# A change to a kernel

A Trainium2 kernel in Tile. Each change is traced through the code before it is run; then its result is given, and at the end why.

## The inputs

From the reference program:

~~~python
D_MODEL = 1024
BATCH = 1
SEQ = 512
DEPTH = 1
HEAD_DIM = 64
N_HEADS = D_MODEL // HEAD_DIM
ML_HEADS = N_HEADS // 4
FOX_HEADS = (N_HEADS - ML_HEADS) // 2
MOBA_HEADS = N_HEADS - ML_HEADS - FOX_HEADS
FOX_W = FOX_HEADS * HEAD_DIM
ML_W = ML_HEADS * HEAD_DIM
MOBA_W = MOBA_HEADS * HEAD_DIM
Q_BLOCK = 128
ML_CHUNK = 64
ML_CONV = 4
MOBA_BLOCK = 256
MOBA_TOPK = 3
ALIBI_MAX = 8.0
D_FF = ((8 * D_MODEL // 3 + 255) // 256) * 256
EPS = 1e-6
SPLIT_SIZES = (FOX_W, FOX_W, FOX_W, FOX_HEADS,
               ML_W, ML_W, ML_W, ML_HEADS, ML_HEADS, ML_W,
               MOBA_W, MOBA_W, MOBA_W)
IN_COLS = sum(SPLIT_SIZES)
kernel_name = 'hybrid_fox_mlstm_moba_block'
_drawn_inputs = setup_inputs
def setup_inputs(seed: int = 0) -> dict:
    key = jax.random.key(seed)
    ks = jax.random.split(key, 22)
    n = jax.random.normal
    f32 = jnp.float32
    return {
        'x': n(ks[0], (BATCH, SEQ, D_MODEL), f32),
        'c': n(ks[1], (BATCH, D_MODEL), f32),
        'w_ada': n(ks[2], (DEPTH, D_MODEL, 6 * D_MODEL), f32) * (0.5 * D_MODEL ** -0.5),
        'b_ada': n(ks[3], (DEPTH, 6 * D_MODEL), f32) * 0.01,
        'norm1_g': 1.0 + 0.02 * n(ks[4], (DEPTH, D_MODEL), f32),
        'norm2_g': 1.0 + 0.02 * n(ks[5], (DEPTH, D_MODEL), f32),
        'w_in': n(ks[6], (DEPTH, D_MODEL, IN_COLS), f32) * D_MODEL ** -0.5,
        'fox_f_bias': 2.0 + 0.1 * n(ks[7], (DEPTH, FOX_HEADS), f32),
        'fox_q_g': 1.0 + 0.02 * n(ks[8], (DEPTH, HEAD_DIM), f32),
        'fox_k_g': 1.0 + 0.02 * n(ks[9], (DEPTH, HEAD_DIM), f32),
        'ml_conv_w': n(ks[10], (DEPTH, ML_CONV, 2 * ML_W), f32) * ML_CONV ** -0.5,
        'ml_conv_b': 0.01 * n(ks[11], (DEPTH, 2 * ML_W), f32),
        'ml_i_bias': 0.1 * n(ks[12], (DEPTH, ML_HEADS), f32),
        'ml_f_bias': 3.0 + 0.1 * n(ks[13], (DEPTH, ML_HEADS), f32),
        'ml_h_g': 1.0 + 0.02 * n(ks[14], (DEPTH, ML_W), f32),
        'moba_q_g': 1.0 + 0.02 * n(ks[15], (DEPTH, HEAD_DIM), f32),
        'moba_k_g': 1.0 + 0.02 * n(ks[16], (DEPTH, HEAD_DIM), f32),
        'w_out': n(ks[17], (DEPTH, D_MODEL, D_MODEL), f32) * D_MODEL ** -0.5,
        'w_gate_up': n(ks[18], (DEPTH, D_MODEL, 2 * D_FF), f32) * D_MODEL ** -0.5,
        'w_down': n(ks[19], (DEPTH, D_FF, D_MODEL), f32) * D_FF ** -0.5,
    }
def setup_inputs(seed=0):
    import zlib
    import numpy as np
    out = dict(_drawn_inputs(seed))
    spreads = {}
    factors = {'b_ada': 5.728,
     'norm1_g': 8.0,
     'norm2_g': 8.0,
     'fox_f_bias': 8.0,
     'fox_q_g': 8.0,
     'fox_k_g': 8.0,
     'ml_conv_b': 64.0,
     'ml_i_bias': 64.0,
     'ml_f_bias': 8.0,
     'ml_h_g': 51.671,
     'moba_q_g': 8.0,
     'moba_k_g': 8.0}
    for name, (base, spread) in spreads.items():
        noise = np.random.default_rng([zlib.crc32(name.encode()), seed]).standard_normal(out[name].shape)
        drawn = base * np.exp(spread * noise) if base else spread * noise
        out[name] = __import__('jax').numpy.asarray(drawn.astype(out[name].dtype))
    for name, factor in factors.items():
        out[name] = (out[name] * factor).astype(out[name].dtype)
    return out
~~~

## The kernel

This version passes the check below.

~~~python
from contextlib import ExitStack
import concourse.bass as bass
import concourse.tile as tile
from concourse import mybir
from concourse.masks import make_identity
from concourse._compat import with_exitstack
F32 = mybir.dt.float32
F32R = mybir.dt.float32r
I32 = mybir.dt.int32
AF = mybir.ActivationFunctionType
ALU = mybir.AluOpType
AX = mybir.AxisListType
PSUM = bass.MemoryType.PSUM
P = 128
SEQ = 512
NT = SEQ // P
D = 1024
NK = D // P
DFF = 2816
NJ = DFF // P
EPS = 1e-6
NPRM = 88
NS = 4
WB = 6
WS = 4
SHK = 6
PRE = 4
FIRST = 12.5
RATE = 1.1
POST = 58
PREP = 4
LAG = 2
ADA0 = 6
OKT = (0, 1, 2, 5, 3, 4)
PTB = 2
SB = 4
BIG = 1e30
SQD = 1
WLG = 2
HFD = ()
ORD = "LWXCST"
OW = 0
OX = 0
OC = 2
OT = 3
FQ, FK, FV, FF = 0, 384, 768, 1152
MQK, MV, MO = 1158, 1670, 1934
BQ, BK, BV = 2190, 2574, 2958
@with_exitstack
def hybrid_block_kernel(
    ctx: ExitStack,
    tc: tile.TileContext,
    x, c, w_ada, b_ada, w_in, ml_h_g, w_out, w_gate_up, w_down, prm, gate_b, alibi, out,
    dbg=None,
):
    nc = tc.nc
    V, S, G, TE, SY = nc.vector, nc.scalar, nc.gpsimd, nc.tensor, nc.sync
    dbg = dbg or {}
    def dump(key, src):
        if key in dbg:
            SY.dma_start(dbg[key], src)
    cp = ctx.enter_context(tc.tile_pool(name="cp", bufs=1))
    ps = ctx.enter_context(tc.tile_pool(name="ps", bufs=1, space=PSUM))
    PSB = {"g": 4, "s": 2, "t": 2}
    def bank(tag, name):
        return ps.tile([P, 512], F32, tag=tag, name=name, bufs=PSB[tag])
    def f32(ap):
        return ap.bitcast(F32)
    ident = cp.tile([P, P], F32, name="ident")
    make_identity(nc, ident)
    ones = cp.tile([P, P], F32, name="ones")
    G.memset(ones, 1.0)
    tri = cp.tile([P, P], F32, name="tri")
    G.memset(tri, 1.0)
    G.affine_select(out=tri, in_=tri, pattern=[[1, P]], compare_op=ALU.is_ge,
                    fill=0.0, base=0, channel_multiplier=-1)
    mask = cp.tile([P, 512], F32, name="mask")
    G.memset(mask, 0.0)
    G.affine_select(out=mask[:, 384:512], in_=mask[:, 384:512], pattern=[[-1, P]],
                    compare_op=ALU.is_ge, fill=BIG, base=0, channel_multiplier=1)
    maskT = cp.tile([P, P], F32, name="maskT")
    G.memset(maskT, 0.0)
    G.affine_select(out=maskT, in_=maskT, pattern=[[1, P]], compare_op=ALU.is_ge,
                    fill=BIG, base=0, channel_multiplier=-1)
    cT = cp.tile([P, 8], F32, name="cT")
    SY.dma_start(cT, c[0].rearrange("(p k) -> p k", k=8))
    prmT = cp.tile([P, NPRM], F32, name="prmT")
    SY.dma_start(prmT, prm)
    gbias = cp.tile([P, 14], F32, name="gbias")
    SY.dma_start(gbias, gate_b.partition_broadcast(P))
    cs = cp.tile([P, 8], F32, name="cs")
    S.activation(cs, cT, AF.Silu)
    b1sc = cp.tile([P, 2, 8], F32, name="b1sc")
    V.tensor_scalar(b1sc[:, 0, :], prmT[:, 8:16], 1.0, None, op0=ALU.add)
    V.tensor_scalar(b1sc[:, 1, :], prmT[:, 32:40], 1.0, None, op0=ALU.add)
    gq8 = cp.tile([P, 2], F32, name="gq8")
    V.tensor_scalar(gq8[:, 0:1], prmT[:, 84:85], -0.125, None, op0=ALU.mult)
    V.tensor_scalar(gq8[:, 1:2], prmT[:, 86:87], -0.125, None, op0=ALU.mult)
    w_ada_v = w_ada[0].rearrange("(p k) n -> p k n", k=8)
    tiny = ctx.enter_context(tc.tile_pool(name="tiny", bufs=2))
    def rsqrt_(y, v, tag):
        shp = list(v.shape)
        sh = tiny.tile(shp, I32, tag=tag + "s", name=tag + "s")
        a = tiny.tile(shp, F32, tag=tag + "a", name=tag + "a")
        b = tiny.tile(shp, F32, tag=tag + "b", name=tag + "b")
        V.tensor_scalar(sh, v.bitcast(I32), 1, None, op0=ALU.logical_shift_right)
        V.tensor_scalar(y.bitcast(I32), sh, -1.0, float(0x5F3759DF), op0=ALU.mult, op1=ALU.add)
        for _ in range(3):
            V.scalar_tensor_tensor(a, y, -0.5, v, op0=ALU.mult, op1=ALU.mult)
            V.tensor_tensor(b, a, y, op=ALU.mult)
            V.scalar_tensor_tensor(y, b, 1.5, y, op0=ALU.add, op1=ALU.mult)
    def mm3(o, ah, al, wh, wl, start, stop):
        TE.matmul(o, ah, wh, start=start, stop=False)
        TE.matmul(o, ah, wl, start=False, stop=False)
        TE.matmul(o, al, wh, start=False, stop=stop)
    g1b = cp.tile([P, D], F32, name="g1b")
    mod2 = cp.tile([P, 2, 8], F32, name="mod2")
    actp = ctx.enter_context(tc.tile_pool(name="actp", bufs=1))
    st = ExitStack()
    def act_tile(name, dt=F32R):
        return actp.tile([P, 512], dt, tag="act", name=name, bufs=26)
    def act_pair(name):
        return act_tile(name + "h"), act_tile(name + "l")
    hnT = [act_pair(f"hn{k}") for k in range(NK)]
    yT = [None] * NK
    qkz = [act_tile(f"qkz{m}", F32) for m in range(4)]
    adp = ctx.enter_context(tc.tile_pool(name="adp", bufs=2))
    wp = ctx.enter_context(tc.tile_pool(name="wp", bufs=WB))
    def wload(src, n, name, lo=None):
        s_ = wp.tile([P, 512], F32, tag="ws", name=name + "s", bufs=WS)
        for a, o in (src if isinstance(src, list) else [(src, 0)]):
            if len(a.shape) == 3:
                w_ = a.shape[1] * a.shape[2]
                SY.dma_start(s_[:, o:o + w_].rearrange("p (a b) -> p a b", a=a.shape[1]), a)
            else:
                SY.dma_start(s_[:, o:o + a.shape[-1]], a)
        h_ = wp.tile([P, 512], F32R, tag="wh", name=name + "h")
        S.activation(h_[:, :n], s_[:, :n], AF.Copy)
        l_ = wp.tile([P, 512], F32R, tag="wl", name=name + "l")
        (lo or V).tensor_tensor(l_[:, :n], s_[:, :n], f32(h_[:, :n]), op=ALU.subtract)
        return h_, l_
    with ExitStack() as s0:
        xp = s0.enter_context(tc.tile_pool(name="xp", bufs=1))
        ap_ = s0.enter_context(tc.tile_pool(name="ap", bufs=2))
        xt = []
        ss = cp.tile([P, NT], F32, name="ss")
        v1 = cp.tile([P, NT], F32, name="v1")
        rs = cp.tile([P, NT], F32, name="rs")
        for t in range(NT):
            xx = xp.tile([P, D], F32, name=f"x{t}")
            SY.dma_start(xx, x[0, t * P:(t + 1) * P, :])
            xt.append(xx)
        for th in (slice(0, 2), slice(2, 4)):
            t0, t1 = th.start, th.start + 1
            sq = [ap_.tile([P, D], F32, tag=f"sq{i}", name=f"sq{t0 + i}", bufs=1) for i in range(2)]
            S.activation(sq[0], xt[t0], AF.Square, accum_out=ss[:, t0:t0 + 1])
            if SQD:
                V.tensor_tensor_reduce(out=sq[1], in0=xt[t1], in1=xt[t1], op0=ALU.mult, op1=ALU.add,
                                       scale=1.0, scalar=0.0, accum_out=ss[:, t1:t1 + 1])
            else:
                S.activation(sq[1], xt[t1], AF.Square, accum_out=ss[:, t1:t1 + 1])
            V.tensor_scalar(v1[:, th], ss[:, th], 1.0 / D, EPS, op0=ALU.mult, op1=ALU.add)
            rsqrt_(rs[:, th], v1[:, th], "n4")
            V.tensor_scalar(xt[t0], xt[t0], rs[:, t0:t1], None, op0=ALU.mult)
            S.activation(xt[t1], xt[t1], AF.Copy, scale=rs[:, t1:t1 + 1])
        gT = [bank("g", f"gT{m}") for m in range(4)]
        box = {}
        def st_load(kc):
            asc = ap_.tile([P, 8, P], F32, tag="asc", name=f"asc{kc}", bufs=4)
            SY.dma_start(asc, w_ada_v[:, :, D + kc * P:D + kc * P + P])
            ash = ap_.tile([P, 8, P], F32, tag="ash", name=f"ash{kc}", bufs=4)
            SY.dma_start(ash, w_ada_v[:, :, kc * P:kc * P + P])
            box["a", kc] = asc, ash
        def st_sum(kc):
            asc, ash = box["a", kc]
            a1 = ap_.tile([P, P], F32, tag="a1", name=f"a1{kc}")
            a2 = ap_.tile([P, P], F32, tag="a2", name=f"a2{kc}")
            V.tensor_scalar(a1, asc[:, 0, :], cs[:, 0:1], None, op0=ALU.mult)
            S.activation(a2, ash[:, 0, :], AF.Copy, scale=cs[:, 0:1])
            for k in range(1, 8):
                V.scalar_tensor_tensor(a1, asc[:, k, :], cs[:, k:k + 1], a1, op0=ALU.mult, op1=ALU.add)
                if k < SHK:
                    S.activation(ash[:, k, :], ash[:, k, :], AF.Copy, scale=cs[:, k:k + 1])
                    G.tensor_tensor(a2, a2, ash[:, k, :], op=ALU.add)
            box["s", kc] = a1, a2
        def st_w(kc):
            box["w", kc] = wload(w_in[0, kc * P:(kc + 1) * P, MQK:MQK + 512], 512, f"w0{kc}",
                                 G if kc % 4 < WLG else V)
        def st_px(kc):
            px = bank("s", f"px{kc}")
            for t in range(NT):
                TE.transpose(px[:, t * P:(t + 1) * P], xt[t][:, kc * P:(kc + 1) * P], ident)
            box["px", kc] = px
        def st_mod(kc):
            asc, ash = box["a", kc]
            a1, a2 = box["s", kc]
            pc = bank("t", f"pc{kc}")
            for k in range(SHK, 8):
                TE.matmul(pc[:, 1:2], ash[:, k, :], cs[:, k:k + 1], start=k == SHK, stop=False)
            TE.matmul(pc[:, 1:2], a2, ones[:, 0:1], start=SHK == 8, stop=True)
            TE.matmul(pc[:, 0:1], a1, ones[:, 0:1], start=True, stop=True)
            m1 = ap_.tile([P, 2], F32, tag="m1", name=f"m1{kc}")
            V.scalar_tensor_tensor(m1[:, 0:1], pc[:, 0:1], b1sc[:, 0, kc:kc + 1],
                                   prmT[:, 48 + kc:49 + kc], op0=ALU.add, op1=ALU.mult)
            V.tensor_tensor(m1[:, 1:2], pc[:, 1:2], prmT[:, kc:kc + 1], op=ALU.add)
            px = box["px", kc]
            hf = ap_.tile([P, 512], F32, tag="hf", name=f"hf{kc}", bufs=2)
            if kc % 8 in HFD:
                V.tensor_scalar(hf, px, m1[:, 0:1], m1[:, 1:2], op0=ALU.mult, op1=ALU.add)
            else:
                S.activation(hf, px, AF.Identity, scale=m1[:, 0:1], bias=m1[:, 1:2])
            hh, hl = hnT[kc]
            S.activation(hh, hf, AF.Copy)
            V.tensor_tensor(hl, hf, f32(hh), op=ALU.subtract)
        def st_T(kc):
            hh, hl = hnT[kc]
            wh, wl = box["w", kc]
            for part in ((wh, hh), (wl, hh), (wh, hl)):
                for m in range(4):
                    ms = slice(m * P, (m + 1) * P)
                    TE.matmul(gT[m], part[0][:, ms], part[1], start=kc == 0 and part[0] is wh and part[1] is hh,
                              stop=kc == NK - 1 and part[1] is hl)
        stages = {"L": (st_load, 0), "S": (st_sum, 0), "W": (st_w, OW), "X": (st_px, OX),
                  "C": (st_mod, OC), "T": (st_T, OT)}
        for i in range(NK + 4):
            for ch in ORD:
                f, off = stages[ch]
                if 0 <= i - off < NK:
                    f(i - off)
        for m in range(4):
            w3 = prmT[:, 76 + m:77 + m]
            cb = prmT[:, 80 + m:81 + m]
            gs_ = ap_.tile([P, 512], F32, tag="gs", name=f"gs{m}", bufs=4)
            if m % 2:
                V.tensor_copy(gs_, gT[m])
            else:
                S.activation(gs_, gT[m], AF.Copy)
            cy = ap_.tile([P, 512], F32, tag="cy", name=f"cy{m}", bufs=4)
            S.activation(cy, gs_, AF.Identity, scale=w3, bias=cb)
            for d in (1, 2, 3):
                wt = prmT[:, 64 + 4 * (3 - d) + m:65 + 4 * (3 - d) + m]
                V.scalar_tensor_tensor(cy[:, d:512], gs_[:, 0:512 - d], wt, cy[:, d:512],
                                       op0=ALU.mult, op1=ALU.add)
            S.activation(qkz[m], cy, AF.Silu)
    for m in range(4):
        dump(f"qkz{m}", qkz[m])
    hp = st.enter_context(tc.tile_pool(name="hp", bufs=1, reuse_waits="tile"))
    steps = []
    def add_group(name, kts, srcf, n, lhs, after):
        box = {}
        def load(kt):
            box["w", kt] = wload(srcf(kt), n, f"{name}w{kt}", G if kt % 2 else V)
        def half(kt, hb):
            if kt == kts[0]:
                for t in (2 * hb, 2 * hb + 1):
                    box[t] = bank("g", f"{name}{t}")
            wh, wl = box["w", kt]
            ah, al = lhs(kt)
            for t in (2 * hb, 2 * hb + 1):
                tsl = slice(t * P, (t + 1) * P)
                mm3(box[t][:, :n], ah[:, tsl], al[:, tsl], wh[:, :n], wl[:, :n],
                    kt == kts[0], kt == kts[-1])
            if kt == kts[-1] and hb == 1:
                after([box[t] for t in range(NT)])
        for kt in kts:
            steps.append((lambda kt=kt: load(kt), lambda hb, kt=kt: half(kt, hb)))
    KTS = list(range(NK))
    def hn(kt):
        return hnT[kt]
    Vm = [hp.tile([P, NT, 2, 130], F32R, tag="V", name=f"Vm{i}", bufs=4) for i in range(2)]
    for i in range(2):
        G.memset(f32(Vm[i][:, :, :, 128:130]), 1.0)
    gt = hp.tile([P, NT, 14], F32, name="gt")
    ng = [P, NT, 10]
    Fc = hp.tile(ng, F32, name="Fc")
    ar = hp.tile(ng, F32, name="ar")
    em = hp.tile([P, NT, 4], F32, name="em")
    RW = hp.tile([P, 512], F32R, name="RW")
    G.memset(f32(RW[0:64, :]), 0.0)
    sel = hp.tile([64, 4, P], F32R, name="sel")
    AL = hp.tile([64, 512], F32R, name="AL")
    def row_constants():
        self_ = hp.tile([P, 512], F32, tag="P1", name="self_", bufs=SB)[0:64, :]
        sv = self_.rearrange("p (h e) -> p h e", h=4)
        G.memset(self_, 1.0)
        for r0 in (0, 32):
            for sg_ in (1, -1):
                G.affine_select(out=sv[r0:r0 + 32], in_=sv[r0:r0 + 32], pattern=[[sg_, 4], [0, P]],
                                compare_op=ALU.is_ge, fill=0.0, base=0, channel_multiplier=-sg_)
        V.tensor_copy(sel, sv)
        al = hp.tile([P, 512], F32, tag="P1", name="al", bufs=SB)
        SY.dma_start(al[0:6, :], alibi)
        S.activation(AL[0:6, :], al[0:6, :], AF.Copy)
        V.tensor_tensor(AL[32:38, :], al[0:6, :], f32(AL[0:6, :]), op=ALU.subtract)
    def after_a(pA):
        for t in range(NT):
            V.tensor_tensor(gt[:, t, :], pA[t][:, 256:270], gbias, op=ALU.add)
        for t in range(NT):
            for i in range(2):
                src = pA[t][:, i * P:(i + 1) * P].rearrange("p (h e) -> p h e", h=2)
                S.activation(Vm[i][:, t, :, 0:64], src, AF.Copy)
                V.tensor_tensor(Vm[i][:, t, :, 64:128], src, f32(Vm[i][:, t, :, 0:64]), op=ALU.subtract)
    def gates_1():
        fx = gt[:, :, 4:14]
        lf, u_, z_, z2, pl = (hp.tile(ng, F32, name=n) for n in ("lf", "u_", "z_", "z2", "pl"))
        V.scalar_tensor_tensor(u_, fx, -1.0, fx, op0=ALU.mult, op1=ALU.max)
        S.activation(u_, u_, AF.Exp, scale=-1.0)
        V.tensor_scalar(z_, u_, 2.0, None, op0=ALU.add)
        V.reciprocal(z_, z_)
        V.tensor_tensor(z_, z_, u_, op=ALU.mult)
        V.tensor_tensor(z2, z_, z_, op=ALU.mult)
        V.tensor_scalar(pl, z2, 1.0 / 17.0, None, op0=ALU.mult)
        for kk in range(7, 0, -1):
            V.scalar_tensor_tensor(pl, pl, 1.0 / (2 * kk + 1), z2, op0=ALU.add, op1=ALU.mult)
        V.scalar_tensor_tensor(pl, pl, 1.0, z_, op0=ALU.add, op1=ALU.mult)
        V.tensor_scalar(lf, fx, 0.0, None, op0=ALU.min)
        V.scalar_tensor_tensor(lf, pl, -2.0, lf, op0=ALU.mult, op1=ALU.add)
        pre = hp.tile([P, 2, 10], F32, name="pre")
        V.tensor_tensor(pre[:, 0, :], lf[:, 0, :], lf[:, 1, :], op=ALU.add)
        V.tensor_tensor(pre[:, 1, :], pre[:, 0, :], lf[:, 2, :], op=ALU.add)
        return lf, pre
    def gates_2(lf, pre):
        pF = bank("t", "pF")
        for t in range(NT):
            o = pF[:, t * 10:(t + 1) * 10]
            TE.matmul(o, tri, lf[:, t, :], start=True, stop=t == 0)
            if t:
                TE.matmul(o, ones, lf[:, 0, :] if t == 1 else pre[:, t - 2, :], start=False, stop=True)
        V.tensor_copy(Fc, pF[:, 0:40].rearrange("p (t g) -> p t g", t=NT))
        V.tensor_tensor(ar[:, :, 0:4], gt[:, :, 0:4], Fc[:, :, 0:4], op=ALU.subtract)
        V.tensor_copy(ar[:, :, 4:10], Fc[:, :, 4:10])
    def gates_3():
        pR = bank("t", "pR")
        for t in range(NT):
            TE.transpose(pR[0:10, t * P:(t + 1) * P], ar[:, t, :], ident)
        rr = hp.tile([P, 512], F32, tag="P1", name="rr", bufs=SB)
        V.tensor_copy(rr[0:10, :], pR[0:10, :])
        Mr = hp.tile([P, 512], F32, tag="P1", name="Mr", bufs=SB)[0:4, :]
        V.tensor_tensor_scan(Mr, rr[0:4, :], rr[0:4, :], 0.0, op0=ALU.max, op1=ALU.max)
        S.activation(RW[0:4, :], Mr, AF.Copy)
        V.tensor_tensor(RW[32:36, :], Mr, f32(RW[0:4, :]), op=ALU.subtract)
        S.activation(RW[64:74, :], rr[0:10, :], AF.Copy)
        rh = hp.tile([P, 512], F32, tag="P1", name="rh", bufs=SB)
        V.tensor_copy(rh[0:10, :], f32(RW[64:74, :]))
        V.tensor_tensor(RW[96:106, :], rr[0:10, :], rh[0:10, :], op=ALU.subtract)
        return Mr
    def gates_4(Mr):
        pM = bank("t", "pM")
        for t in range(NT):
            TE.transpose(pM[:, t * 4:(t + 1) * 4], Mr[:, t * P:(t + 1) * P], ident[0:4, 0:4])
        V.tensor_tensor(em, Fc[:, :, 0:4], pM[:, 0:16].rearrange("p (t g) -> p t g", t=NT), op=ALU.add)
        S.activation(em, em, AF.Exp, scale=-1.0)
    def ada_half(c0, name, bias):
        acc = adp.tile([P, 512], F32, tag="aacc", name=name, bufs=1)
        for k in range(8):
            s_ = adp.tile([P, 512], F32, tag="ast", name=f"{name}s{k}", bufs=2)
            SY.dma_start(s_, w_ada_v[:, k, c0:c0 + 512])
            if k == 0:
                V.tensor_scalar(acc, s_, cs[:, 0:1], None, op0=ALU.mult)
            else:
                V.scalar_tensor_tensor(acc, s_, cs[:, k:k + 1], acc, op0=ALU.mult, op1=ALU.add)
            yield
        if bias:
            s_ = adp.tile([P, 512], F32, tag="ast", name=f"{name}b", bufs=2)
            SY.dma_start(s_[0:1, :], b_ada[:, c0:c0 + 512])
            V.tensor_tensor(acc[0:1, :], acc[0:1, :], s_[0:1, :], op=ALU.add)
        yield
        return acc
    def ada_row(c0, dst, name):
        for hf_ in range(2):
            acc = yield from ada_half(c0 + 512 * hf_, f"{name}{hf_}", True)
            pb = bank("t", f"{name}p{hf_}")
            TE.matmul(pb, ones, acc, start=True, stop=True)
            S.activation(dst[:, 512 * hf_:512 * hf_ + 512], pb, AF.Copy)
    def ada_col(c0, name, idx):
        m = mod2[:, idx, :]
        for hf_ in range(2):
            acc = yield from ada_half(c0 + 512 * hf_, f"{name}{hf_}", False)
            pb = bank("t", f"{name}p{hf_}")
            for k in range(4):
                TE.matmul(pb[:, k:k + 1], acc[:, k * P:(k + 1) * P], ones[:, 0:1], start=True, stop=True)
            h4 = slice(4 * hf_, 4 * hf_ + 4)
            b_ = b1sc[:, 1, h4] if idx == 0 else prmT[:, 24 + 4 * hf_:28 + 4 * hf_]
            V.tensor_tensor(m[:, h4], pb[:, 0:4], b_, op=ALU.add)
        if idx == 0:
            V.tensor_tensor(m, m, prmT[:, 56:64], op=ALU.mult)
    def ada_all():
        yield from ada_row(2 * D, g1b, "g1")
        yield from ada_col(4 * D, "sc2", 0)
        yield from ada_col(3 * D, "sh2", 1)
    ada = ada_all()
    MIX = [hp.tile([P, 512], F32R, name=f"MIX{i}") for i in range(NS)]
    K1 = [hp.tile([P, 512], F32R, name=f"K1{i}") for i in range(NS)]
    Q2 = [hp.tile([P, 512], F32R, name=f"Q2{i}") for i in range(NS)]
    K2 = [hp.tile([P, 512], F32R, name=f"K2{i}") for i in range(NS)]
    for i in range(NS):
        G.memset(f32(Q2[i][64:66, :]), 1.0)
    slot_no = [0]
    def pairt(name):
        return hp.tile([P, 512], F32R, tag="pair", name=name, bufs=4)
    def cpd(dst, src):
        SY.dma_start(f32(dst), f32(src))
    def stack(qh, ql, kh, kl, bias=None):
        ops = []
        for j in range(2):
            js = slice(64 * j, 64 * j + 64)
            i_ = slot_no[0] = (slot_no[0] + 1) % NS
            mix, k1, q2, k2 = MIX[i_], K1[i_], Q2[i_], K2[i_]
            cpd(mix[0:64, :], qh[js, :])
            cpd(mix[64:128, :], ql[js, :])
            cpd(k1[0:64, :], kh[js, :])
            cpd(k1[64:128, :], kh[js, :])
            cpd(q2[0:64, :], qh[js, :])
            cpd(k2[0:64, :], kl[js, :])
            if bias is not None:
                bt, b0 = bias(j)
                cpd(k2[64:65, :], bt[b0:b0 + 1, :])
                cpd(k2[65:66, :], bt[b0 + 32:b0 + 33, :])
            ops.append((mix, k1, q2, k2))
        return ops
    def split_chunk(ci, src, eng):
        yT[ci] = act_pair(f"y{ci}")
        yh, yl = yT[ci]
        S.activation(yh, src, AF.Copy)
        eng.tensor_tensor(yl, src, f32(yh), op=ALU.subtract)
    gmo = hp.tile([P, NT, 256], F32, name="gmo")
    def after_e(pE):
        hgb = hp.tile([P, 256], F32, tag="rsq", name="hgb", bufs=2)
        SY.dma_start(hgb, ml_h_g.partition_broadcast(P))
        for t in range(NT):
            S.activation(gmo[:, t, :], pE[t][:, 0:256], AF.Tanh, scale=0.5)
            G.tensor_scalar(gmo[:, t, :], gmo[:, t, :], 0.5, 0.5, op0=ALU.mult, op1=ALU.add)
            G.tensor_tensor(gmo[:, t, :], gmo[:, t, :], hgb, op=ALU.mult)
    NSLOT = 80
    at = {i: [] for i in range(-10, NSLOT)}
    def plan_mlstm(pr, s0):
        b = {}
        def prep():
            zq, zk = qkz[pr], qkz[2 + pr]
            qh, ql, kh, kl = (pairt(f"m{n}{pr}") for n in ("qh", "ql", "kh", "kl"))
            S.activation(qh, zq, AF.Copy)
            G.tensor_tensor(ql, zq, f32(qh), op=ALU.subtract)
            S.activation(kh, zk, AF.Copy, scale=0.125)
            V.scalar_tensor_tensor(kl, zk, 0.125, f32(kh), op0=ALU.mult, op1=ALU.subtract)
            b["ops"] = stack(qh, ql, kh, kl)
            b["num"] = hp.tile([P, NT, 2, 64], F32, tag="num", name=f"num{pr}", bufs=2)
            b["den"] = tiny.tile([P, NT, 2], F32, tag="den", name=f"den{pr}", bufs=2)
        def front(j, kt):
            h = 2 * pr + j
            mix, k1, q2, k2 = b["ops"][j]
            if kt == 0:
                b["mb"] = mb = bank("t", f"mb{h}")
                TE.matmul(mb, sel[:, h, :], RW[0:64, :], start=True, stop=True)
                b["smh", j] = hp.tile([P, 1664], F32R, tag="PTh", name=f"smh{h}", bufs=PTB)
                b["sml", j] = hp.tile([P, 1664], F32R, tag="PTl", name=f"sml{h}", bufs=PTB)
            mb, smh, sml = b["mb"], b["smh", j], b["sml", j]
            n = 512 - P * kt
            q0 = kt * P
            sb = bank("s", f"ms{h}{kt}")
            TE.matmul(sb[:, :n], k1[:, q0:q0 + P], mix[:, q0:], start=True, stop=False)
            TE.matmul(sb[:, :n], k2[0:64, q0:q0 + P], q2[0:64, q0:], start=False, stop=True)
            ac = ar[:, kt, h:h + 1]
            E = hp.tile([P, 512], F32, tag="P1", name=f"E{h}{kt}", bufs=SB)
            V.scalar_tensor_tensor(E[:, 0:P], mb[:, q0:q0 + P], ac, maskT,
                                   op0=ALU.subtract, op1=ALU.max)
            S.activation(E[:, 0:P], E[:, 0:P], AF.Exp, scale=-1.0)
            if n > P:
                S.activation(E[:, P:n], mb[:, q0 + P:], AF.Exp, scale=-1.0, bias=ac)
            sm = hp.tile([P, 512], F32, tag="P1", name=f"sm{h}{kt}", bufs=SB)
            V.tensor_tensor(sm[:, :n], sb[:, :n], E[:, :n], op=ALU.mult)
            dst = slice(512 * kt, 512 * kt + n)
            S.activation(smh[:, dst], sm[:, :n], AF.Copy)
            G.tensor_tensor(sml[:, dst], sm[:, :n], f32(smh[:, dst]), op=ALU.subtract)
        def pv(j, q2_):
            h = 2 * pr + j
            smh, sml, num, den = b["smh", j], b["sml", j], b["num"], b["den"]
            ob = bank("t", f"mo{h}{q2_}")
            for qq in range(2):
                qt = 2 * q2_ + qq
                oo = ob[:, 130 * qq:130 * qq + 130]
                for part in (smh, sml):
                    for kt in range(qt + 1):
                        blk = slice(384 * kt + P * qt, 384 * kt + P * qt + P)
                        TE.matmul(oo, part[:, blk], Vm[pr][:, kt, j, :],
                                  start=kt == 0 and part is smh, stop=kt == qt and part is sml)
            ov = ob[:, 0:260].rearrange("p (a e) -> p a e", a=2)
            ts_ = slice(2 * q2_, 2 * q2_ + 2)
            nl = hp.tile([P, 2, 64], F32, tag="nl", name=f"nl{h}{q2_}", bufs=2)
            S.activation(nl, ov[:, :, 64:128], AF.Copy)
            V.tensor_tensor(num[:, ts_, j, :], ov[:, :, 0:64], nl, op=ALU.add)
            V.tensor_copy(den[:, ts_, j], ov[:, :, 128])
        def post_1():
            num, den = b["num"], b["den"]
            bc = [P, NT, 2, 64]
            ab = tiny.tile([P, NT, 2], F32, tag="ab", name=f"ab{pr}")
            V.scalar_tensor_tensor(ab, den, -1.0, den, op0=ALU.mult, op1=ALU.max)
            V.tensor_tensor(ab, ab, em[:, :, 2 * pr:2 * pr + 2], op=ALU.max)
            V.reciprocal(ab, ab)
            V.tensor_tensor(num, num, ab.unsqueeze(3).to_broadcast(bc), op=ALU.mult)
            hsq = hp.tile(bc, F32, tag="yp", name=f"hsq{pr}", bufs=2)
            S.activation(hsq, num, AF.Square)
            hv = tiny.tile([P, NT, 2], F32, tag="hv", name=f"hv{pr}")
            hr = tiny.tile([P, NT, 2], F32, tag="hr", name=f"hr{pr}")
            V.tensor_reduce(hv, hsq, axis=AX.X, op=ALU.add)
            V.tensor_scalar(hv, hv, 1.0 / 64, EPS, op0=ALU.mult, op1=ALU.add)
            rsqrt_(hr, hv, "n8")
            V.tensor_tensor(num, num, hr.unsqueeze(3).to_broadcast(bc), op=ALU.mult)
            ym = num.rearrange("p t h e -> p t (h e)")
            V.tensor_tensor(ym, ym, gmo[:, :, pr * P:(pr + 1) * P], op=ALU.mult)
            b["ym"] = ym
        def post_2():
            pt = bank("t", f"myt{pr}")
            for t in range(NT):
                TE.transpose(pt[:, t * P:(t + 1) * P], b["ym"][:, t, :], ident)
            split_chunk(3 + pr, pt, V)
        at[s0 - 3].append(prep)
        for j in range(2):
            for kt in range(NT):
                at[s0 + 4 * j + kt].append(lambda j=j, kt=kt: front(j, kt))
            at[s0 + 4 * j + 3].append(lambda j=j: pv(j, 0))
            at[s0 + 4 * j + 5].append(lambda j=j: pv(j, 1))
        at[POST + pr].append(post_1)
        at[POST + pr + 3].append(post_2)
    proj = {}
    def add_qkv(nm, c0, pr):
        def after(gg):
            raw = hp.tile([P, NT, 4, 64], F32, tag="raw", name=f"{nm}raw{pr}", bufs=2)
            vt = hp.tile([P, NT * 256], F32R, tag="V", name=f"{nm}v{pr}", bufs=4,
                         padded_shape=[P, NT * 260]).rearrange("p (t b e) -> p t b e", t=NT, b=4)
            ssq = tiny.tile([P, NT, 4], F32, tag="ssq", name=f"{nm}ssq{pr}")
            rst = tiny.tile([P, NT, 4], F32, tag="rst", name=f"{nm}rst{pr}")
            for t in range(NT):
                src = gg[t][:, 0:256].rearrange("p (h e) -> p h e", h=4)
                S.activation(raw[:, t], src, AF.Copy)
                vs = gg[t][:, 256:384].rearrange("p (b e) -> p b e", b=2)
                S.activation(vt[:, t, 0:4:3, :], vs, AF.Copy)
                V.tensor_tensor(vt[:, t, 1:3, :], vs, f32(vt[:, t, 0:4:3, :]), op=ALU.subtract)
                sq = hp.tile([P, 4, 64], F32, tag="rsq", name=f"{nm}sq{pr}{t}", bufs=2)
                S.activation(sq, raw[:, t], AF.Square)
                V.tensor_reduce(ssq[:, t, :], sq, axis=AX.X, op=ALU.add)
            V.tensor_scalar(ssq, ssq, 1.0 / 64, EPS, op0=ALU.mult, op1=ALU.add)
            rsqrt_(rst, ssq, "n16")
            G.tensor_tensor(raw, raw, rst.unsqueeze(3).to_broadcast([P, NT, 4, 64]), op=ALU.mult)
            proj[nm, pr] = raw, vt
        add_group(f"{nm}{pr}", KTS, lambda kt: w_in[0, kt * P:(kt + 1) * P, c0:c0 + 1152].rearrange(
            "p (s n) -> p s n", s=3)[:, :, pr * P:(pr + 1) * P], 384, hn, after)
    def blkview(tl, qt):
        full = tl[:, P * qt:P * qt + 1]
        ap = [list(full.ap[0]), [384, qt + 1], [1, P]]
        return bass.AP(tensor=full.tensor, offset=full.offset, ap=ap)
    def plan_softmax(nm, pr, s0, gq, gk, brow, ci):
        b = {}
        def prep(i):
            raw, vt = proj[nm, pr]
            gcol, lab = ((gq, "q"), (gk, "k"))[i]
            pt = bank("t", f"{nm}{lab}t{pr}")
            for t in range(NT):
                TE.transpose(pt[:, t * P:(t + 1) * P],
                             raw[:, t, 2 * i:2 * i + 2, :].rearrange("p a e -> p (a e)"), ident)
            hi, lo = pairt(f"{nm}{lab}h{pr}"), pairt(f"{nm}{lab}l{pr}")
            S.activation(hi, pt, AF.Copy, scale=gcol)
            V.scalar_tensor_tensor(lo, pt, gcol, f32(hi), op0=ALU.mult, op1=ALU.subtract)
            b[lab] = hi, lo
            if i == 1:
                b["ops"] = stack(*b["q"], *b["k"], bias=lambda j: brow(2 * pr + j))
                b["yp"] = hp.tile([P, 512], F32, tag="yp", name=f"{nm}yp{pr}", bufs=2)
        def front(j, qt):
            h = 2 * pr + j
            mix, k1, q2, k2 = b["ops"][j]
            n = (qt + 1) * P
            qs = slice(qt * P, (qt + 1) * P)
            sb = bank("s", f"{nm}s{h}{qt}")
            TE.matmul(sb[:, :n], mix[:, qs], k1[:, :n], start=True, stop=False)
            TE.matmul(sb[:, :n], q2[0:66, qs], k2[0:66, :n], start=False, stop=True)
            mn = tiny.tile([P, 1], F32, tag="mn", name=f"{nm}mn{h}{qt}", bufs=4)
            V.tensor_tensor_reduce(out=sb[:, :n], in0=sb[:, :n], in1=mask[:, 512 - n:512],
                                   op0=ALU.add, op1=ALU.min, scale=1.0, scalar=3e38, accum_out=mn)
            p1 = hp.tile([P, 512], F32, tag="P1", name=f"{nm}p1{h}{qt}", bufs=SB)
            ls = tiny.tile([P, 1], F32, tag="ls", name=f"{nm}ls{h}{qt}", bufs=4)
            S.activation(p1[:, :n], sb[:, :n], AF.Exp, scale=-1.0, bias=mn, accum_out=ls)
            V.reciprocal(ls, ls)
            G.tensor_scalar(p1[:, :n], p1[:, :n], ls, 1.0, op0=ALU.mult, op1=ALU.mult)
            b["p", j, qt] = p1
        def back(j, qt):
            h = 2 * pr + j
            if qt == 0:
                b["pth", j] = hp.tile([P, 1664], F32R, tag="PTh", name=f"{nm}pth{h}", bufs=PTB)
                b["ptl", j] = hp.tile([P, 1664], F32R, tag="PTl", name=f"{nm}ptl{h}", bufs=PTB)
            p1 = b["p", j, qt]
            pt = bank("t", f"{nm}pt{h}{qt}")
            for kt in range(qt + 1):
                TE.transpose(pt[:, kt * P:(kt + 1) * P], p1[:, kt * P:(kt + 1) * P], ident)
            src = pt[:, :(qt + 1) * P].rearrange("p (k e) -> p k e", e=P)
            dh, dl = blkview(b["pth", j], qt), blkview(b["ptl", j], qt)
            S.activation(dh, src, AF.Copy)
            V.tensor_tensor(dl, src, f32(dh), op=ALU.subtract)
        def pv(j):
            h = 2 * pr + j
            js = slice(64 * j, 64 * j + 64)
            yp, vt = b["yp"], proj[nm, pr][1]
            pth, ptl = b["pth", j], b["ptl", j]
            ob = bank("t", f"{nm}o{h}")
            for part in (pth, ptl):
                for kt in range(NT):
                    lv = vt[:, kt, 2 * j:2 * j + 2, :].rearrange("p a e -> p (a e)")
                    TE.matmul(ob[:, kt * P:], lv, part[:, 512 * kt:384 * kt + 512],
                              start=kt == 0 and part is pth, stop=kt == NT - 1 and part is ptl)
            os_ = slice(64 - 64 * j, 128 - 64 * j)
            S.activation(yp[js, :], ob[os_, :], AF.Copy)
            V.tensor_tensor(yp[js, :], ob[js, :], yp[js, :], op=ALU.add)
            if j == 1:
                dump(f"y{ci}", yp)
                split_chunk(ci, yp, G if ci < 7 else V)
        at[s0 - PREP].append(lambda: prep(0))
        at[s0 - PREP + 1].append(lambda: prep(1))
        for j in range(2):
            for qt in range(NT):
                at[s0 + 4 * j + qt].append(lambda j=j, qt=qt: front(j, qt))
                at[s0 + 4 * j + qt + LAG].append(lambda j=j, qt=qt: back(j, qt))
            at[s0 + 4 * j + 3 + LAG + 1].append(lambda j=j: pv(j))
    x1 = []
    def add_x1(t, hf_, pb, eng):
        hs = slice(512 * hf_, 512 * hf_ + 512)
        tm = hp.tile([P, 512], F32, tag="P1", name=f"ot{t}{hf_}", bufs=SB)
        V.tensor_tensor(tm, pb, g1b[:, hs], op=ALU.mult)
        eng.tensor_tensor(x1[t][hf_], x1[t][hf_], tm, op=ALU.add)
    def wo(kc, hf_):
        return w_out[0, kc * P:(kc + 1) * P, 512 * hf_:512 * hf_ + 512]
    def load_x1():
        x1.extend([[act_tile(f"x1{t}{b}", F32) for b in range(2)] for t in range(NT)])
        for b in range(2):
            for t in range(NT):
                SY.dma_start(x1[t][b], x[0, t * P:(t + 1) * P, 512 * b:512 * b + 512])
    def after_o(hf_):
        def f(gg):
            for t in range(NT):
                add_x1(t, hf_, gg[t], G)
        return f
    add_group("A", KTS, lambda kt: [(w_in[0, kt * P:(kt + 1) * P, MV:MV + 264], 0),
                                    (w_in[0, kt * P:(kt + 1) * P, FF:FF + 6], 264)], 270, hn, after_a)
    add_qkv("F", FQ, 0)
    add_qkv("F", FQ, 1)
    add_qkv("F", FQ, 2)
    for pr in range(3):
        add_qkv("B", BQ, pr)
    add_group("E", KTS, lambda kt: w_in[0, kt * P:(kt + 1) * P, MO:MO + 256], 256, hn, after_e)
    for hf_ in range(2):
        add_group(f"o{hf_}", OKT, lambda kt, hf_=hf_: wo(kt, hf_), 512, lambda kt: yT[kt], after_o(hf_))
    gs = {}
    row_constants()
    def g12():
        gs["lf"] = gates_1()
    def g3():
        gates_2(*gs["lf"])
    def g4():
        gs["M"] = gates_3()
    plan_mlstm(0, 0)
    plan_mlstm(1, 8)
    for i in range(3):
        plan_softmax("F", i, 16 + 8 * i, gq8[:, 0:1], prmT[:, 85:86], lambda h: (RW, 68 + h), i)
    for i in range(3):
        plan_softmax("B", i, 40 + 8 * i, gq8[:, 1:2], prmT[:, 87:88], lambda h: (AL, h), 5 + i)
    queue = []
    for i in sorted(at):
        queue += [(i + k / len(at[i]), f) for k, f in enumerate(at[i])]
    extra = {8: [g12], 9: [g3], 10: [g4], 11: [lambda: gates_4(gs["M"])],
             len(steps) - 2 * len(OKT) + 2: [load_x1]}
    def attend(now):
        while queue and (now is None or queue[0][0] <= (now - FIRST) * RATE):
            queue.pop(0)[1]()
    for j in range(PRE):
        steps[j][0]()
    for j, (load, half) in enumerate(steps):
        if j + PRE < len(steps):
            steps[j + PRE][0]()
        attend(j)
        half(0)
        attend(j + 0.5)
        for f in extra.get(j, []):
            f()
        half(1)
        if j >= ADA0:
            next(ada, None)
    for _ in ada:
        pass
    late = {}
    for kc in (6, 7):
        for hf_ in range(2):
            late[kc, hf_] = wload(wo(kc, hf_), 512, f"ol{kc}{hf_}", G if hf_ else V)
    lk = sorted({kc for kc, _ in late})
    attend(None)
    for t in range(NT):
        tsl = slice(t * P, (t + 1) * P)
        pbs = [bank("g", f"ol{t}{hf_}") for hf_ in range(2)]
        for kc in lk:
            for hf_ in range(2):
                wh, wl = late[kc, hf_]
                yh, yl = yT[kc]
                mm3(pbs[hf_], yh[:, tsl], yl[:, tsl], wh, wl, kc == lk[0], kc == lk[-1])
        for hf_ in range(2):
            add_x1(t, hf_, pbs[hf_], V)
    for t in range(NT):
        for b in range(2):
            dump(f"x1{t}{b}", x1[t][b])
    st.close()
    fp = ctx.enter_context(tc.tile_pool(name="fp", bufs=1, reuse_waits="tile"))
    ss2 = fp.tile([P, NT, 2], F32, name="ss2")
    v2 = fp.tile([P, NT], F32, name="v2")
    r2 = fp.tile([P, NT], F32, name="r2")
    g2b = fp.tile([P, D], F32, name="g2b")
    h2 = [act_pair(f"h2{k}") for k in range(NK)]
    for hb in range(2):
        tt = (2 * hb, 2 * hb + 1)
        th = slice(2 * hb, 2 * hb + 2)
        xn = [fp.tile([P, D], F32, tag=f"xn{i}", name=f"xn{t}") for i, t in enumerate(tt)]
        for i, t in enumerate(tt):
            for b in range(2):
                S.activation(xn[i][:, 512 * b:512 * b + 512], x1[t][b], AF.Square,
                             accum_out=ss2[:, t, b:b + 1])
        V.tensor_tensor(v2[:, th], ss2[:, th, 0], ss2[:, th, 1], op=ALU.add)
        V.tensor_scalar(v2[:, th], v2[:, th], 1.0 / D, EPS, op0=ALU.mult, op1=ALU.add)
        rsqrt_(r2[:, th], v2[:, th], "n2")
        for i, t in enumerate(tt):
            for b in range(2):
                V.tensor_scalar(xn[i][:, 512 * b:512 * b + 512], x1[t][b], r2[:, t:t + 1], None,
                                op0=ALU.mult)
        tsl = slice(256 * hb, 256 * hb + 256)
        for kp in range(NK // 2):
            px = bank("s", f"p2{hb}{kp}")
            hf = fp.tile([P, 512], F32, tag="hf2", name=f"hf2{hb}{kp}", bufs=2)
            for kk in range(2):
                kc = 2 * kp + kk
                for i in range(2):
                    TE.transpose(px[:, (2 * kk + i) * P:(2 * kk + i + 1) * P],
                                 xn[i][:, kc * P:(kc + 1) * P], ident)
                o = slice(256 * kk, 256 * kk + 256)
                sc_, sh_ = mod2[:, 0, kc:kc + 1], mod2[:, 1, kc:kc + 1]
                if kk:
                    V.tensor_scalar(hf[:, o], px[:, o], sc_, sh_, op0=ALU.mult, op1=ALU.add)
                else:
                    S.activation(hf[:, o], px[:, o], AF.Identity, scale=sc_, bias=sh_)
                S.activation(h2[kc][0][:, tsl], hf[:, o], AF.Copy)
                V.tensor_tensor(h2[kc][1][:, tsl], hf[:, o], f32(h2[kc][0][:, tsl]), op=ALU.subtract)
    gu_v = w_gate_up[0].rearrange("p (b n) -> p b n", b=2)
    aT = [(fp.tile([P, 512], F32R, name=f"ah{j}"), fp.tile([P, 512], F32R, name=f"al{j}"))
          for j in range(NJ)]
    ada2 = ada_row(5 * D, g2b, "g2")
    def glu(j, gate, up):
        sg = fp.tile([P, 512], F32, tag="sg", name=f"sg{j}", bufs=2)
        if isinstance(gate, tuple):
            for g_, u_, o in zip(gate, up, (slice(0, 256), slice(256, 512))):
                S.activation(sg[:, o], g_[:, 0:256], AF.Silu)
                V.tensor_tensor(sg[:, o], u_[:, 0:256], sg[:, o], op=ALU.mult)
        else:
            S.activation(sg, gate, AF.Silu)
            V.tensor_tensor(sg, up, sg, op=ALU.mult)
        S.activation(aT[j][0], sg, AF.Copy)
        G.tensor_tensor(aT[j][1], sg, f32(aT[j][0]), op=ALU.subtract)
    def wgu(kc, j0, n):
        return gu_v[kc * P:(kc + 1) * P, :, j0 * P:j0 * P + n]
    for j, tags in ((0, "gggg"), (1, "sstt")):
        ws = [wload([(wgu(2 * k, j, P), 0), (wgu(2 * k + 1, j, P), 256)], 512, f"fw{j}{k}")
              for k in range(NK // 2)]
        bb = [bank(tg, f"f{j}{i}") for i, tg in enumerate(tags)]
        for hb in range(2):
            hs = slice(256 * hb, 256 * hb + 256)
            for kc in range(NK):
                wh, wl = ws[kc // 2]
                hh, hl = h2[kc]
                for i in range(2):
                    o = bb[2 * hb + i][:, 0:256]
                    cs_ = slice(256 * (kc % 2) + i * P, 256 * (kc % 2) + (i + 1) * P)
                    TE.matmul(o, wh[:, cs_], hh[:, hs], start=kc == 0, stop=False)
                    TE.matmul(o, wh[:, cs_], hl[:, hs], start=False, stop=False)
                    TE.matmul(o, wl[:, cs_], hh[:, hs], start=False, stop=kc == NK - 1)
        glu(j, (bb[0], bb[2]), (bb[1], bb[3]))
    for jp in range(1, NJ // 2):
        tags = ("s", "s", "t", "t") if jp % 2 == 0 else ("g", "g", "g", "g")
        bb = [bank(tg, f"f{jp}{i}") for i, tg in enumerate(tags)]
        for kc in range(NK):
            wh, wl = wload(wgu(kc, 2 * jp, 256), 512, f"fw{jp}{kc}")
            hh, hl = h2[kc]
            for i in range(4):
                cs_ = slice(i * P, (i + 1) * P)
                TE.matmul(bb[i], wh[:, cs_], hh, start=kc == 0, stop=False)
                TE.matmul(bb[i], wh[:, cs_], hl, start=False, stop=False)
                TE.matmul(bb[i], wl[:, cs_], hh, start=False, stop=kc == NK - 1)
        for i in range(2):
            glu(2 * jp + i, bb[i], bb[2 + i])
        for _ in range(3):
            next(ada2, None)
    for hf_ in range(2):
        hs = slice(512 * hf_, 512 * hf_ + 512)
        tags = ("s", "s", "t", "t") if hf_ == 1 else ("g", "g", "g", "g")
        gg = [bank(tg, f"d{hf_}{t}") for t, tg in enumerate(tags)]
        for j in range(NJ):
            wh, wl = wload(w_down[0, j * P:(j + 1) * P, hs], 512, f"dw{hf_}{j}")
            for t in range(NT):
                tsl = slice(t * P, (t + 1) * P)
                mm3(gg[t], aT[j][0][:, tsl], aT[j][1][:, tsl], wh, wl, j == 0, j == NJ - 1)
        for t in range(NT):
            ot = fp.tile([P, 512], F32, tag="sg", name=f"fo{hf_}{t}", bufs=2)
            V.tensor_tensor(ot, gg[t], g2b[:, hs], op=ALU.mult)
            V.tensor_tensor(ot, ot, x1[t][hf_], op=ALU.add)
            SY.dma_start(out[0, t * P:(t + 1) * P, hs], ot)
_SMALL = ["norm1_g", "norm2_g", "ml_conv_w", "ml_conv_b"]
def _layout(inputs):
    import numpy as np
    got = {n: np.ascontiguousarray(inputs[n]) for n in
           ("x", "c", "w_ada", "b_ada", "w_in", "ml_h_g", "w_out", "w_gate_up", "w_down")}
    rows = [inputs["b_ada"]] + [inputs[n] for n in _SMALL]
    for n in ("fox_q_g", "fox_k_g", "moba_q_g", "moba_k_g"):
        rows += [inputs[n], inputs[n]]
    flat = np.concatenate([np.asarray(r).reshape(-1) for r in rows])
    got["prm"] = np.ascontiguousarray(flat.reshape(NPRM, P).T)
    got["gate_b"] = np.concatenate([np.asarray(inputs[n]).reshape(1, -1)
                                    for n in ("ml_i_bias", "ml_f_bias", "fox_f_bias")], axis=1)
    slopes = np.exp2(-8.0 * np.arange(1, 7, dtype=np.float32) / 6).astype(np.float32)
    got["alibi"] = np.ascontiguousarray(-slopes[:, None] * np.arange(SEQ, dtype=np.float32)[None, :])
    return got
def kernel(**inputs):
    import concourse.bacc as _bacc
    import concourse.tile as _tile
    from concourse import mybir as _mybir
    from concourse.bass_utils import run_bass_kernel_spmd as _run
    nc = _bacc.Bacc("TRN2", target_bir_lowering=False, num_devices=1,
                    dynamic_dma_scratch_size=1024)
    arrays, args = {}, []
    for name, a in _layout(inputs).items():
        arrays[f"in_{name}_dram"] = a
        args.append(nc.dram_tensor(f"in_{name}_dram", a.shape, _mybir.dt.from_np(a.dtype), kind="ExternalInput").ap())
    args.append(nc.dram_tensor("out_0_dram", (1, SEQ, D), _mybir.dt.float32, kind="ExternalOutput").ap())
    with _tile.TileContext(nc) as tc:
        hybrid_block_kernel(tc, *args)
    r = _run(nc, [arrays], core_ids=[0])
    return r.results[0]["out_0_dram"]
~~~

## The check

Each version is built for the chip and then run in the instruction-level simulator with its race detector on. The run must end, and the outputs must be finite and agree with the reference within bounds. A version can fail by a data race, a semaphore race, a deadlock, NaN or inf, wrong values, a read of memory that it has not written, or a refusal by the build. The simulator fills memory that was never written with NaN and refuses most reads of bytes that still belong to an earlier tile. Tile gives a tile its slot at its first write; tiles of one tag take their slots in the order in which the code first writes them, while other ready work may be reordered; a deadlock over slots is found when the kernel is built.

## Change 1, to the kernel above

~~~diff
--- before.py
+++ after.py
@@ -35,6 +35,7 @@
 PTB = 2
 SB = 4
 BIG = 1e30
+ORDER1 = 1
 SQD = 1
 WLG = 2
 HFD = ()
@@ -46,6 +47,25 @@
 FQ, FK, FV, FF = 0, 384, 768, 1152
 MQK, MV, MO = 1158, 1670, 1934
 BQ, BK, BV = 2190, 2574, 2958
+class _InOrder:
+    def __init__(self, tc, eng, on):
+        self._tc, self._eng, self._on, self._last = tc, eng, on, None
+    def __getattr__(self, name):
+        f = getattr(self._eng, name)
+        def call(*a, **k):
+            r = f(*a, **k)
+            ins = getattr(r, "ins", None)
+            if ins is None or not self._on[0]:
+                self._last = None
+            else:
+                if self._last is not None:
+                    self._tc.add_manual_dep(
+                        ins, self._last.name,
+                        mybir.DependencyInfo(mybir.DependencyClass.NoSync, mybir.DependencyReason.DATA),
+                        reason="issue order")
+                self._last = ins
+            return r
+        return call
 @with_exitstack
 def hybrid_block_kernel(
     ctx: ExitStack,
@@ -56,6 +76,8 @@
     nc = tc.nc
     V, S, G, TE, SY = nc.vector, nc.scalar, nc.gpsimd, nc.tensor, nc.sync
     dbg = dbg or {}
+    in_order = [ORDER1]
+    V, S, G, TE, SY = (_InOrder(tc, e, in_order) for e in (V, S, G, TE, SY))
     def dump(key, src):
         if key in dbg:
             SY.dma_start(dbg[key], src)
@@ -244,6 +266,7 @@
             S.activation(qkz[m], cy, AF.Silu)
     for m in range(4):
         dump(f"qkz{m}", qkz[m])
+    in_order[0] = 0
     hp = st.enter_context(tc.tile_pool(name="hp", bufs=1, reuse_waits="tile"))
     steps = []
     def add_group(name, kts, srcf, n, lhs, after):
~~~

### Trace

1. The diff, hunk by hunk.
 - `ORDER1 = 1` is a new module constant.
 - Class `_InOrder` wraps an engine. Each call's instruction gets a NoSync edge to the previous call's instruction on that engine while `on[0]` is true, and otherwise the chain is cut.
 - In the kernel, `in_order = [ORDER1]` is created and `V, S, G, TE, SY` become wrappers sharing that list.
 - `in_order[0] = 0` follows the `qkz` dumps and precedes pool `hp`.
 - No tile, shape, tag, bank count, operand or index changes. Affected is the issue order of the first phase, with its tags `s`, `t`, `g`, `asc`, `ash`, `a1`, `a2`, `ws`, `wh`, `wl`, `hf`, `m1` among others.

2. Do the wrappers break plain Python use? `(lo or V)` tests an object whose class defines neither `__bool__` nor `__len__`; implicit truth tests bypass instance `__getattr__`, so the wrapper is truthy. `self._tc`, `self._eng`, `self._on` and `self._last` are set in `__init__`, so they never reach `__getattr__`. `G if kc % 4 < WLG else V` passes wrappers. `make_identity(nc, ident)` uses the raw engines and stays outside the chain. Arguments pass through unchanged, so operand legality is untouched.

3. Which way does the edge point? The call is `add_manual_dep(ins, self._last.name, ...)`, with the newer instruction first and the older one named second. The documented form is `(from_inst, to_inst.name)`, and the companion helper adds an edge to the given instruction from each later one. The newer instruction therefore follows the older one. Within one engine the chain reproduces the text order, and data edges also point backwards in the text, so those two kinds alone form no cycle.

4. A third kind of edge exists: a tile's first write waits for a slot, and that waits for all accessors of the tile formerly holding it. Such an edge can point forward in the text if an old tile's last reader is written after the new tile's first write. The test for each rotating tag is whether more tiles are live at a first write, in text order, than the tag has slots.

5. The stage loop uses `ORD = "LWXCST"`, `OX = 0`, `OC = 2`, `OW = 0`, `OT = 3`, and L and S at offset 0. By hand:
 - i=0: load 0, w 0, px 0, sum 0.
 - i=1: load 1, w 1, px 1, sum 1.
 - i=2: load 2, w 2, px 2, mod 0, sum 2.
 - i=3: load 3, w 3, px 3, mod 1, sum 3, T 0.
 - i=5, a middle trip: load 5, w 5, px 5, mod 3, sum 5, T 2.
 - i=10, the last with work: T 7 alone; i=11 does nothing.

6. Tags `asc` and `ash`, 4 slots. At load i, the tiles still needed by later text are i-1 and i-2, plus the new one, so three. At load 4, slot 0 was last read by sum 0 for `asc` and by mod 0 at i=2 for `ash`. Both are earlier in the text, so this closes.

7. Tags `a1` and `a2`, 2 slots. Sum 2 writes the third pair. `a1` of 0 and `a2` of 0 are last read by mod 0, and C precedes S in `ORD` at i=2. This closes by one position.

8. Tags `wh` and `wl`, 6 slots: w i is written while T of i-3 is outstanding, so four are live. `ws` has 4 slots and is consumed within `wload`. `hf` and `m1` are consumed within mod. All have room.

9. Tag `s`, `PSB["s"] = 2`: `px = bank("s", f"px{kc}")`. `px0` is first written at i=0 and `px1` at i=1. `px2` is first written at i=2 by `TE.transpose(px[:, t * P:(t + 1) * P], ...)`. At that point `px0` is unread: its only reader is the `hf` operation in `st_mod(0)`, and C stands after X in `ORD`. Three tiles are live in two slots. Can the `px0` reader run ahead of the `px2` transposes all the same?

10. `HFD = ()`, so the reader is `S.activation(hf, px, AF.Identity, scale=m1[:, 0:1], bias=m1[:, 1:2])`. It needs `m1` of 0, which reads `pc[:, 0:1]` and `pc[:, 1:2]`. Those are written by `TE.matmul(pc[:, 1:2], ash[:, k, :], ...)` for k = 6, 7, then by the `a2` and `a1` matmuls. All four are `TE` calls in `st_mod(0)`, written after the four `px2` transposes.

11. In the passing version nothing forces the `pc0` matmuls behind the `px2` transposes: they touch different tiles, and `pc0` takes a free `t` bank. The scheduler may issue them first, `m1` and `hf` of 0 complete, `px0` releases its bank and `px2` starts. Other ready work may be reordered, and this version relies on that.

12. With the chain active, `TE` calls in text are px0 (4), px1 (4), px2 (4), then the `pc0` matmuls. The first `pc0` matmul has an edge to the last `px2` transpose, and each transpose to the one before it. The circle is: first `px2` transpose needs the slot of `px0` or `px1`; `px0` needs `hf0`; `hf0` needs `m1` of 0; that needs the `pc0` matmuls; those need the `px2` transposes. Does `px1` offer another exit? Its reader is in `st_mod(1)`, whose `TE` matmuls come at i=3, later still in the chain.

13. Is the chain really live here? `in_order[0]` is 1 until after the `qkz` dumps, well past the stage loop, and all the transposes and matmuls in question go through `TE`. An edge needs the engine call's result to carry `ins`; that wrapper line is evidently written for this, though its definition is not printed. NoSync adds no semaphore wait, but it does bind scheduler order, and that is enough to close the circle.

14. Remaining places. The `g` banks `gT0..3` fill four slots with no fifth before `in_order[0] = 0`. The `gs` and `cy` tags have 4 slots for 4 tiles. `sq0` and `sq1`, single slots, are rewritten only after their sole writer. After the flag is cleared each call sets `_last` to None, so later phases get no edge. Whether a NoSync edge could displace a real same-engine wait is not shown, and it would matter only if the schedule completed.

15. Weighing: the single fault met is the cycle over the two `s` banks at i=2. It depends on no timing, since text order and slot count fix it, and slot allocation happens while the build schedules. The forecast is that scheduling stops with the `px2` transposes waiting for a bank that only later-ordered TensorE work can free.

Verdict before the run: it deadlocks (chance of passing: 5 in 100).

### Result

The version deadlocked.

~~~text
DeadlockException: Deadlock detected!
Tile px2_274 (needed by I-275, InstMatmult from kernel.py::56) is waiting for a slot of tag 's' of pool 'ps' (bufs=2); all of that tag's slots are held by px0_202, px1_238.
Tile ash4_374 (needed by I-375, InstDMACopy from kernel.py::56) is waiting for a slot of tag 'ash' of pool 'ap' (bufs=4); all of that tag's slots are held by ash0_194, ash1_230, ash2_266, ash3_314.
Tile g11_1303 (needed by I-1306, InstTensorScalarPtr from kernel.py::56) is waiting for a slot of tag 'aacc' of pool 'adp' (bufs=1); all of that tag's slots are held by g10_915.
Tile g11s2_1406 (needed by I-1407, InstDMACopy from kernel.py::56) is waiting for a slot of tag 'ast' of pool 'adp' (bufs=2); all of that tag's slots are held by g11s0_1304, g11s1_1355.
If the tiles on a line above must be live at the same time, raise bufs= for their tag or give some of them another tag.
  line 856, in kernel: with _tile.TileContext(nc) as tc:
~~~

## Trying a fix

Steps 9 to 12 found this fault: `px2_274` waits on tag `s` while `px0_202` and `px1_238` hold its two slots. Every `C` must precede the `X` of the same trip. Reordering `ORD` supplies that and keeps all edges; a third `s` bank would exceed the eight PSUM banks.

~~~diff
--- before.py
+++ after.py
@@ -40,5 +40,5 @@
 WLG = 2
 HFD = ()
-ORD = "LWXCST"
+ORD = "LWCXST"
 OW = 0
 OX = 0
~~~

At i=2 `st_mod(0)` now reads `px0` before `px2` is first written, so two `s` tiles are live at most. Its inputs come from i=0. `ash0` is released before load 4, and `a1`, `a2`, `wh` and `hf` keep room; the `aacc` and `ast` waits are likely downstream. No space is added. The remaining risk is that a NoSync edge displaces a real same-engine wait, which the deadlock would have hidden; that seems unlikely. Chance of passing: 88 in 100.

The patched version passed the check.

The run confirms that the reordered text builds and passes, without a race under the check; it was not run on a chip. The patch cures the fault for the check. It gives up placing the px transposes ahead of `st_mod` in a trip. "Every `C` must precede the `X` of the same trip" is too wide: it applies where `OC` is `OX` plus 2, as it is here, and `C` at i=8 and i=9 has no `X` beside it. `OC = 1` would by the code also serve, untested.

## Why change 1 failed

The rule is that a new tile of a full tag waits for the last use of an old one, and that last use, with everything it depends on, may not be ordered behind the new tile's first write. The two `s` banks come from `PSB`, and the ordering comes from the edges of `_InOrder`. Before the change nothing tied the `pc0` matmuls behind the px2 transposes, so they could be ordered first.

On a chip. The build stops while the instructions are being ordered, so no program exists and nothing reaches a chip.

The trace in hindsight. Steps 9 to 12 decided it, and they hold. Step 6 gives one count for two tags, and three live tiles at a load holds for `ash` alone: `st_mod` unpacks `asc` but never reads it, so `asc` of i-1 is last read by sum i-1 and only the new tile is live. The four slots of `ash` do suffice in text order, as the patched version bears out. Step 13 rested on an unprinted definition, the `ins` attribute of a call's result; the deadlock makes it likely that the edges were really recorded. Step 14 left open whether a NoSync edge could displace a real wait; the patched version shows no race under the check.

To carry over. When a change pins an engine's instructions to text order, find for each rotating tag the first write that needs one slot more than the tag has, and the last uses of the tiles that hold the slots, with everything those uses depend on. If every one of those last uses is ordered behind that write, directly or through something it depends on, the build deadlocks, and free reordering may have hidden it before.
